# Finishing the last token tile's MLA query and key heads on GpSimd instead of VectorE, with a handover semaphore for the sums of squares

A Trainium2 kernel in raw Bass, reviewed for correctness before it was run.

## The reference

~~~python
import math
import jax, jax.numpy as jnp
from jax import lax
import numpy as np
D_MODEL = 1024
BATCH = 1
SEQ = 1024
DEPTH = 1
CHUNK = 64
Q_BLOCK = 128
EPS = 1e-6
MIX_WIDTH = D_MODEL
SB_HEAD_DIM = 64
SB_HEADS = (MIX_WIDTH // 2) // SB_HEAD_DIM
SB_WIDTH = SB_HEADS * SB_HEAD_DIM
MLA_V = 64
MLA_HEADS = (MIX_WIDTH - SB_WIDTH) // MLA_V
MLA_WIDTH = MLA_HEADS * MLA_V
MLA_NOPE = 64
MLA_ROPE = 32
MLA_Q_RANK = 384
MLA_KV_RANK = 256
ROPE_THETA = 10000.0
IN_SPLITS = (SB_WIDTH, SB_WIDTH, SB_WIDTH, MLA_Q_RANK, MLA_KV_RANK, MLA_ROPE)
IN_WIDTH = sum(IN_SPLITS)
MEM_TOKENS = 256
MEM_HEADS = 4
MEM_HEAD_DIM = D_MODEL // MEM_HEADS
N_GROUPS = 4
EXPERTS_PER_GROUP = 4
N_EXPERTS = N_GROUPS * EXPERTS_PER_GROUP
EXPERT_TOP_K = 2
EXPERT_FF = 512
kernel_name = "hybrid_stickbreak_mla_mem_hmoe_layer"
def rms_norm(x, g):
    xf = x.astype(jnp.float32)
    y = xf * lax.rsqrt(jnp.mean(xf * xf, axis=-1, keepdims=True) + EPS)
    return (y * g.astype(jnp.float32)).astype(x.dtype)
def rope_tables(positions, rot_dim, dtype):
    half = rot_dim // 2
    inv_freq = ROPE_THETA ** (-(jnp.arange(half, dtype=jnp.float32) * 2.0 / rot_dim))
    ang = positions.astype(jnp.float32)[..., None] * inv_freq
    return jnp.cos(ang).astype(dtype), jnp.sin(ang).astype(dtype)
def apply_rope(x, cos, sin):
    half = x.shape[-1] // 2
    x1, x2 = x[..., :half], x[..., half:]
    return jnp.concatenate([x1 * cos - x2 * sin, x2 * cos + x1 * sin], axis=-1)
def stick_breaking_attention(q, k, v):
    S, dh = q.shape[2], q.shape[3]
    scale = dh ** -0.5
    outs = []
    for qb in range(S // Q_BLOCK):
        q0 = qb * Q_BLOCK
        L = q0 + Q_BLOCK
        z = jnp.einsum('bhqd,bhkd->bhqk', q[:, :, q0:L], k[:, :, :L]).astype(jnp.float32) * scale
        t_idx = q0 + jnp.arange(Q_BLOCK)[:, None]
        s_idx = jnp.arange(L)[None, :]
        past = s_idx < t_idx
        log_fail = jnp.where(past, jax.nn.log_sigmoid(-z), 0.0)
        between = lax.cumsum(log_fail, axis=3, reverse=True) - log_fail
        w = jnp.where(past, jnp.exp(jax.nn.log_sigmoid(z) + between), 0.0)
        outs.append(jnp.einsum('bhqk,bhkd->bhqd', w.astype(v.dtype), v[:, :, :L]))
    return jnp.concatenate(outs, axis=2)
def chunk_causal_attention(q, k, v):
    S, dk = q.shape[2], q.shape[3]
    scale = dk ** -0.5
    outs = []
    for qb in range(S // Q_BLOCK):
        q0 = qb * Q_BLOCK
        L = q0 + Q_BLOCK
        s = jnp.einsum('bhqd,bhkd->bhqk', q[:, :, q0:L], k[:, :, :L]).astype(jnp.float32) * scale
        t_chunk = (q0 + jnp.arange(Q_BLOCK))[:, None] // CHUNK
        s_chunk = jnp.arange(L)[None, :] // CHUNK
        s = jnp.where(s_chunk <= t_chunk, s, -jnp.inf)
        p = jax.nn.softmax(s, axis=-1)
        outs.append(jnp.einsum('bhqk,bhkd->bhqd', p.astype(v.dtype), v[:, :, :L]))
    return jnp.concatenate(outs, axis=2)
def setup_inputs(seed: int = 0) -> dict:
    key = jax.random.key(seed)
    ks = jax.random.split(key, 40)
    f32 = jnp.float32
    def w(i, shape, fan_in):
        return jax.random.normal(ks[i], shape, f32) * (fan_in ** -0.5)
    def gain(i, n):
        return 1.0 + 0.05 * jax.random.normal(ks[i], (n,), f32)
    x = jax.random.normal(ks[0], (BATCH, SEQ, D_MODEL), f32)
    mem = jax.random.normal(ks[1], (BATCH, MEM_TOKENS, D_MODEL), f32)
    offsets = jax.random.randint(ks[2], (BATCH, 1), 0, 4096, dtype=jnp.int32)
    positions = offsets + jnp.arange(SEQ, dtype=jnp.int32)[None, :]
    return {
        "x": x,
        "mem": mem,
        "positions": positions,
        "norm_mix_g": gain(3, D_MODEL),
        "w_in": w(4, (D_MODEL, IN_WIDTH), D_MODEL),
        "mla_q_norm_g": gain(5, MLA_Q_RANK),
        "w_uq": w(6, (MLA_Q_RANK, MLA_HEADS * (MLA_NOPE + MLA_ROPE)), MLA_Q_RANK),
        "mla_kv_norm_g": gain(7, MLA_KV_RANK),
        "w_ukv": w(8, (MLA_KV_RANK, MLA_HEADS * (MLA_NOPE + MLA_V)), MLA_KV_RANK),
        "mla_qn_g": gain(9, MLA_NOPE),
        "mla_qr_g": gain(10, MLA_ROPE),
        "mla_kn_g": gain(11, MLA_NOPE),
        "mla_kr_g": gain(12, MLA_ROPE),
        "sb_out_g": gain(13, SB_WIDTH),
        "mla_out_g": gain(14, MLA_WIDTH),
        "w_o": w(15, (MIX_WIDTH, D_MODEL), MIX_WIDTH),
        "norm_mem_g": gain(16, D_MODEL),
        "mem_src_g": gain(17, D_MODEL),
        "w_mq": w(18, (D_MODEL, D_MODEL), D_MODEL),
        "w_mkv": w(19, (D_MODEL, 2 * D_MODEL), D_MODEL),
        "mem_qhead_g": gain(20, MEM_HEAD_DIM),
        "mem_khead_g": gain(21, MEM_HEAD_DIM),
        "w_mo": w(22, (D_MODEL, D_MODEL), D_MODEL),
        "norm_moe_g": gain(23, D_MODEL),
        "w_group": w(24, (D_MODEL, N_GROUPS), D_MODEL),
        "b_group": 0.01 * jax.random.normal(ks[25], (N_GROUPS,), f32),
        "w_router": w(26, (D_MODEL, N_EXPERTS), D_MODEL),
        "b_router": 0.01 * jax.random.normal(ks[27], (N_EXPERTS,), f32),
        "w_gate": w(28, (N_EXPERTS, D_MODEL, EXPERT_FF), D_MODEL),
        "w_up": w(29, (N_EXPERTS, D_MODEL, EXPERT_FF), D_MODEL),
        "w_down": w(30, (N_EXPERTS, EXPERT_FF, D_MODEL), EXPERT_FF),
    }
def reference(x, mem, positions, norm_mix_g, w_in, mla_q_norm_g, w_uq, mla_kv_norm_g, w_ukv,
              mla_qn_g, mla_qr_g, mla_kn_g, mla_kr_g, sb_out_g, mla_out_g, w_o,
              norm_mem_g, mem_src_g, w_mq, w_mkv, mem_qhead_g, mem_khead_g, w_mo,
              norm_moe_g, w_group, b_group, w_router, b_router, w_gate, w_up, w_down):
    B, S, D = x.shape
    cos, sin = rope_tables(positions, MLA_ROPE, x.dtype)
    h = x
    for _ in range(DEPTH):
        hn = rms_norm(h, norm_mix_g)
        proj = hn @ w_in
        cuts = list(np.cumsum(IN_SPLITS)[:-1])
        sb_q, sb_k, sb_v, c_q, c_kv, k_rope = jnp.split(proj, cuts, axis=-1)
        to_heads = lambda t: t.reshape(B, S, SB_HEADS, SB_HEAD_DIM).transpose(0, 2, 1, 3)
        sb = stick_breaking_attention(to_heads(sb_q), to_heads(sb_k), to_heads(sb_v))
        sb = sb.transpose(0, 2, 1, 3).reshape(B, S, SB_WIDTH)
        q = (rms_norm(c_q, mla_q_norm_g) @ w_uq).reshape(B, S, MLA_HEADS, MLA_NOPE + MLA_ROPE)
        kv = (rms_norm(c_kv, mla_kv_norm_g) @ w_ukv).reshape(B, S, MLA_HEADS, MLA_NOPE + MLA_V)
        q_nope = rms_norm(q[..., :MLA_NOPE], mla_qn_g)
        q_rope = rms_norm(q[..., MLA_NOPE:], mla_qr_g)
        k_nope = rms_norm(kv[..., :MLA_NOPE], mla_kn_g)
        v_mla = kv[..., MLA_NOPE:]
        k_rope = rms_norm(k_rope, mla_kr_g)
        q_rope = apply_rope(q_rope, cos[:, :, None], sin[:, :, None])
        k_rope = apply_rope(k_rope, cos, sin)
        q_full = jnp.concatenate([q_nope, q_rope], axis=-1)
        k_full = jnp.concatenate(
            [k_nope, jnp.broadcast_to(k_rope[:, :, None], (B, S, MLA_HEADS, MLA_ROPE))], axis=-1)
        mla = chunk_causal_attention(q_full.transpose(0, 2, 1, 3), k_full.transpose(0, 2, 1, 3),
                                     v_mla.transpose(0, 2, 1, 3))
        mla = mla.transpose(0, 2, 1, 3).reshape(B, S, MLA_WIDTH)
        mixed = jnp.concatenate([rms_norm(sb, sb_out_g), rms_norm(mla, mla_out_g)], axis=-1)
        h = h + mixed @ w_o
        hq = rms_norm(h, norm_mem_g)
        mn = rms_norm(mem, mem_src_g)
        mq = rms_norm((hq @ w_mq).reshape(B, S, MEM_HEADS, MEM_HEAD_DIM), mem_qhead_g)
        mkv = (mn @ w_mkv).reshape(B, MEM_TOKENS, 2, MEM_HEADS, MEM_HEAD_DIM)
        mk = rms_norm(mkv[:, :, 0], mem_khead_g)
        mv = mkv[:, :, 1]
        sc = jnp.einsum('bshd,bmhd->bhsm', mq, mk).astype(jnp.float32) * (MEM_HEAD_DIM ** -0.5)
        p = jax.nn.softmax(sc, axis=-1).astype(mv.dtype)
        mo = jnp.einsum('bhsm,bmhd->bshd', p, mv).reshape(B, S, D)
        h = h + mo @ w_mo
        t = rms_norm(h, norm_moe_g).reshape(B * S, D)
        g_prob = jax.nn.softmax((t @ w_group).astype(jnp.float32) + b_group.astype(jnp.float32), axis=-1)
        g_idx = jnp.argmax(g_prob, axis=-1)
        g_w = jnp.take_along_axis(g_prob, g_idx[:, None], axis=-1)
        e_logits = ((t @ w_router).astype(jnp.float32) + b_router.astype(jnp.float32)
                    ).reshape(-1, N_GROUPS, EXPERTS_PER_GROUP)
        e_logits = jnp.take_along_axis(e_logits, g_idx[:, None, None], axis=1)[:, 0]
        e_prob = jax.nn.softmax(e_logits, axis=-1)
        top_p, top_i = lax.top_k(e_prob, EXPERT_TOP_K)
        weights = g_w * top_p / jnp.sum(top_p, axis=-1, keepdims=True)
        expert_id = g_idx[:, None] * EXPERTS_PER_GROUP + top_i
        gates = jnp.sum(jax.nn.one_hot(expert_id, N_EXPERTS, dtype=jnp.float32) * weights[..., None],
                        axis=1).astype(t.dtype)
        moe = jnp.zeros_like(t)
        for e in range(N_EXPERTS):
            he = jax.nn.silu(t @ w_gate[e]) * (t @ w_up[e])
            moe = moe + gates[:, e:e + 1] * (he @ w_down[e])
        h = h + moe.reshape(B, S, D)
    return h
_drawn_inputs = setup_inputs
def setup_inputs(seed=0):
    import zlib
    import numpy as np
    out = dict(_drawn_inputs(seed))
    spreads = {}
    factors = {'mla_qr_g': 2.835,
     'mla_kr_g': 3.291,
     'norm_mem_g': 8.0,
     'mem_src_g': 5.296,
     'mem_qhead_g': 8.0,
     'mem_khead_g': 8.0,
     'b_group': 47.807,
     'b_router': 58.6,
     'norm_moe_g': 7.026}
    for name, (base, spread) in spreads.items():
        noise = np.random.default_rng([zlib.crc32(name.encode()), seed]).standard_normal(out[name].shape)
        drawn = base * np.exp(spread * noise) if base else spread * noise
        out[name] = __import__('jax').numpy.asarray(drawn.astype(out[name].dtype))
    for name, factor in factors.items():
        out[name] = (out[name] * factor).astype(out[name].dtype)
    return out
~~~

## The kernel before

This version passed the check below.

Parts that the change does not touch are left out, as marked.

~~~python
import math
import numpy as np
import concourse.bass as bass
from concourse import mybir
from contextlib import ExitStack
F32 = mybir.dt.float32
F32R = mybir.dt.float32r
BF16 = mybir.dt.bfloat16
I32 = mybir.dt.int32
ACT = mybir.ActivationFunctionType
ALU = mybir.AluOpType
AX = mybir.AxisListType
P = 128
SEQ, DM, MEM = 1024, 1024, 256
T, DC, MT = SEQ // P, DM // P, MEM // P
EPS = 1e-6
HEADS, HD = 8, 64
PAIRS = HEADS // 2
NOPE, ROPE = 64, 32
QK = NOPE + ROPE
HALF = ROPE // 2
QR, KVR = 384, 256
SBW = HEADS * HD
MLA0 = 3 * SBW
MLAW = QR + KVR + ROPE
THETA = 10000.0
MH, MHD = 4, 256
NG, EG = 4, 4
NE, FF = NG * EG, 512
FC = FF // P
GRP = 4
UNITS = {"sb": [(p, g) for g in (1, 0) for p in range(PAIRS)], "mla": [(p, g) for g in (0, 1) for p in range(PAIRS)]}
N_UNITS = 2 * PAIRS
ROWS = 2 * GRP
SLOTS = (2 * SEQ) // P + NE
TAB = SLOTS + 2
PARTS = 4
BIG = 64.0
class Steps:
    def __init__(self, eng, own):
        self.eng, self.own, self.counts, self.last = eng, own, {}, None
    def __call__(self, ins, sem=None):
# ... lines 43 to 45 left out
        self.last = (sem, self.counts[sem.name])
    def settle(self):
        self.eng.wait_ge(*self.last)
def blocks(kind, u):
    return GRP * (UNITS[kind][u][1] + 1)
GROUPS = (("w_v", 2 * SBW, SBW), ("w_q", 0, SBW), ("w_k", SBW, SBW), ("w_cq", MLA0, QR), ("w_ckv", MLA0 + QR, KVR + ROPE),
          ("w_mk0", 0, 512), ("w_mk1", 512, 512), ("w_mv0", 1024, 512), ("w_mv1", 1536, 512))
IN_GROUPS = 5
MO = len(GROUPS)
N_PRODUCTS = (T,) * IN_GROUPS + (MT, MT, 4, 4, 2 * DC)
PRODUCTS = [(g, i) for g, n in enumerate(N_PRODUCTS) for i in range(n)]
FIRST_OF = [PRODUCTS.index((g, 0)) for g in range(len(N_PRODUCTS))] + [len(PRODUCTS)]
COPIED_BY = ("dve", "act", "dve", "act", "act", "act", "act", "dve", "dve", "act")
ORDER = [*range(T)]
FIRST = {"sb": 1, "mla": 0}
# ... lines 61 to 64 left out
ROW_STEPS = {("sb", 8): {-1: (0, 1), 0: (2,), 2: (3,), 3: (4,), 4: (5,), 5: (6,), 6: (7,)},
# ... lines 66 to 69 left out
SCORE_STEPS = {("sb", 8): {0: (2, 3), 3: (4, 5), 5: (6, 7)},
# ... lines 71 to 135 left out
def moe_layer(nc, x, mem, positions, norm_mix_g, w_in, mla_q_norm_g, w_uq, mla_kv_norm_g, w_ukv,
# ... lines 137 to 139 left out
    ROUNDS = transposition_rounds()
    ROUND = {key: i for i, (key, _) in enumerate(ROUNDS)}
    LAST = {(kind, u): ROUND[kind, u, blocks(kind, u) - 1, 1] for kind in ("sb", "mla") for u in range(N_UNITS)}
    EMPTIED = []
# ... lines 144 to 148 left out
    mkT_dram = nc.dram_tensor("mkT_spill", [P, DC * MEM], F32).ap()
    mvo_dram = nc.dram_tensor("mv_times_w_mo_spill", [P, DC * DM], F32).ap()
    v_dram = nc.dram_tensor("value_rows_behind_a_zero_row", [SEQ + 1, SBW], F32).ap()
    tn_dram = nc.dram_tensor("tn_rows", [SEQ, DM], F32).ap()
    ctx = ExitStack()
    with ctx:
        def sem(name):
            return ctx.enter_context(nc.semaphore(name))
        def small(name, shape, dt=F32):
            return ctx.enter_context(nc.sbuf_tensor(name, shape, dt))
        ARENA = 50720
# ... lines 160 to 164 left out
        psum = ctx.enter_context(nc.psum_tensor("psum", [P, 8, 512], F32))
# ... lines 166 to 178 left out
        XIN = 4
# ... lines 180 to 201 left out
        FAILS = 6
# ... lines 203 to 327 left out
        m2 = singles[:, 1:2]
        m2_last = mst[:, 2 * T:2 * T + 2]
        rt2 = singles[:, 2:3]
        STRIP = 32
        wr_all = small("wr", [P, DC * (NG + NE) + STRIP - NG - NE])
        wr = wr_all[:, 0:DC * (NG + NE)].rearrange("p (a b) -> p a b", a=DC)
        strips = rtmp[:, 0, :]
        choose = rtmp[:, 1, 0:NG + NE]
        br = small("br", [P, NG + NE])
        lg = small("lg", [P, T, NG + NE])
# ... lines 338 to 343 left out
        slotf = small("slotf", [P, SLOTS])
        posk = small("posk", [P, 2, T], I32)
        adr = small("adr", [P, 2, 2 * T], I32)
        adrf = small("adrf", [P, 2, 2 * T])
        tokf = small("tokf", [P, T])
        tok1 = small("tok1", [P, T])
        thr = small("thr", [P, T - 1])
        nums = small("nums", [P, 2 * NE], I32)
        eidt = small("eidt", [P, SLOTS], I32)
        newt = small("newt", [P, SLOTS], I32)
        ends_i = small("ends_i", [P, NE], I32)
        idx_all = over("idx_all", I32, 9216, TAB, 2)
        idx = small("idx", [P, 2], I32)
        share = cut(9304, TAB)
        share_high = over("share_high", F32R, 9344, 2 * T)[:, :]
# ... lines 359 to 376 left out
        s_rr = sem("rstd_ready")
        s_xn = sem("input_tile_normed")
        s_t = sem("transposition_bank_full")
        s_te = {"act": sem("transposition_bank_emptied_by_act"), "dve": sem("transposition_bank_emptied_by_dve")}
        s_hh = sem("normed_input_high_ready")
        s_mkn = sem("mem_k_normed")
        s_spill = sem("mem_k_spilled")
        s_vspill = sem("mem_v_times_w_mo_spilled")
        s_wmo = [sem(f"w_mo_loaded{h}") for h in range(MH)]
        s_mk1 = sem("mem_k_reloaded")
        s_vw = sem("value_rows_written")
        s_va = sem("values_moved_by_a_row")
        s_vd = sem("value_differences_ready")
        s_pr = sem("projection_product")
        s_pc = {"act": sem("projection_copied_by_act"), "dve": sem("projection_copied_by_dve")}
        s_s = sem("sb_scores_full")
        s_f = sem("sb_fail_ready")
        s_fm = sem("sb_fail_masked")
        s_w = sem("sb_weights_ready")
        s_pv = sem("sb_value_product")
        s_o = sem("sb_output_copied")
        s_wuq = sem("w_uq_loaded")
        s_cr = sem("mla_down_rstd")
        s_red = sem("mla_squares_summed")
        s_p3 = sem("mla_up_product")
        s_q3 = sem("mla_up_copied")
        s_qkf = sem("mla_heads_ready")
        s_ms = sem("mla_scores_full")
        s_nb = sem("mla_maximum_ready")
        s_e = sem("mla_exp_ready")
        s_pn = sem("mla_probabilities_ready")
        s_mpv = sem("mla_value_product")
        s_mo = sem("mla_output_copied")
        s_wo = sem("w_o_loaded")
        s_wmq = [sem(f"w_mq_loaded{c}") for c in range(DC)]
        s_woh = sem("w_o_high_ready")
        s_wol = sem("w_o_rest_ready")
        s_wqh = sem("w_mq_high_ready")
        s_wql = sem("w_mq_rest_ready")
        s_mvo = [sem(f"mvo_reloaded{i}") for i in range(4)]
        s_mvh = sem("mvo_high_ready")
        s_mvl = sem("mvo_rest_ready")
        s_moeg = sem("moe_gain_loaded")
        s_x = [sem(f"x_tile_loaded{i}") for i in range(2)]
        s_mxh = sem("mix_high_ready")
        s_mxl = sem("mix_rest_ready")
        s_mxq = sem("mix_squared")
        s_msq = sem("mixed_squares")
        s_om = sem("mix_product")
        s_h1 = sem("half_of_mix_added")
        s_h1q = sem("h1_mean_square")
        s_hth1 = sem("h1T_high_ready")
        s_mph = sem("mem_probs_high_ready")
        s_msc = sem("mem_scores_full")
        s_mnb = sem("mem_maximum_ready")
# ... lines 432 to 485 left out
        GAINS = 11
        FIRST_ROWS = 16 * T
# ... lines 488 to 507 left out
        def _(sp):
# ... lines 509 to 581 left out
            sp.wait_ge(s_pr, len(PRODUCTS))
            sp.dma_start(w_q, chunks(w_uq, 0, HEADS * QK)).then_inc(s_wuq, 16)
            for k in range(2):
                for half in range(2):
                    sp.dma_start(w_kv[k][half], w_ukv[rows(k), 512 * half:512 * half + 512]).then_inc(s_wuq, 16)
            sp.wait_ge(s_o, N_UNITS)
            sp.dma_start(wo_raw[:, :, :], chunks(w_o, 0, DM)).then_inc(s_wo, 16)
            for h in range(HEADS):
                sp.wait_ge(s_ms, ROWS * (PAIRS + h // 2 + 1))
                sp.dma_start(wmq_raw[:, h, :], w_mq[rows(h), :]).then_inc(s_wmq[h], 16)
            def load_x(j):
# ... lines 593 to 641 left out
        def _(pool):
            do = Steps(pool, s_pool)
            INV = (np.float32(THETA) ** (-(np.arange(HALF, dtype=np.float32) * np.float32(2.0) / np.float32(ROPE)))).astype(np.float32)
            do(pool.memset(ident[:, :], 0.0))
            do(pool.memset(ones[:, :], 1.0))
            for j in range(HALF):
                do(pool.memset(invf[:, j:j + 1], float(INV[j])))
            do.settle()
            do(pool.affine_select(out=ident[:, :], in_=ident[:, :], compare_op=ALU.not_equal, fill=1.0,
                                  base=0, pattern=[[-1, P]], channel_multiplier=1))
            do(pool.affine_select(out=before[:, :], in_=ones[:, :], compare_op=ALU.is_gt, fill=0.0,
                                  base=0, pattern=[[1, P]], channel_multiplier=-1))
            do(pool.iota(nums[:, 0:NE], pattern=[[1, NE]], base=0, channel_multiplier=0))
            do(pool.iota(nums[:, NE:NE + T - 1], pattern=[[P, T - 1]], base=P, channel_multiplier=0))
            do(pool.iota(nums[:, NE + T:NE + 2 * T], pattern=[[P, T]], base=0, channel_multiplier=1))
            do(pool.iota(eidt[:, :], pattern=[[1, SLOTS]], base=0, channel_multiplier=0))
            do.settle()
            do(pool.tensor_copy(tie4[:, :], nums[:, 0:EG]))
            do(pool.tensor_copy(thr[:, :], nums[:, NE:NE + T - 1]))
            do(pool.tensor_copy(tokf[:, :], nums[:, NE + T:NE + 2 * T]))
            do(pool.tensor_copy(slotf[:, :], eidt[:, :]))
            do.settle()
            do(pool.tensor_scalar(tok1[:, :], tokf[:, :], 1.0, None, ALU.add))
            do(pool.tensor_scalar(tie4[:, :], tie4[:, :], -1.0, float(EG), ALU.mult, ALU.add))
            do(pool.tensor_scalar(pad_row[:, :], tokf[:, 0:1], float(SEQ + 1), None, ALU.add))
            do(pool.memset(v_ahead[0:1, 0, :], 0.0))
            do(pool.memset(tiny[:, :], 0.0), s_const)
            for n in range(ROWS * N_UNITS):
                u, r, a = row("sb", n)
                t = GRP * UNITS["sb"][u][1] + r
                block_ = f_sb[:, n % FAILS, t * P:(t + 1) * P]
                pool.wait_ge(s_f, n + 1)
                pool.affine_select(out=block_, in_=block_, compare_op=ALU.is_gt, fill=1.0, base=0,
                                   pattern=[[-1, P]], channel_multiplier=1).then_inc(s_fm, 1)
            pool.wait_ge(s_qkf, T)
            whole = rtmp[:, 4, :].bitcast(I32)
            do(pool.iota(whole, pattern=[[1, P]], base=0, channel_multiplier=0))
            do.settle()
            do(pool.tensor_copy(lane, whole), s_lane)
            do(pool.tensor_copy(slot_no, whole[:, 0:TAB]), s_lane)
            pool.wait_ge(s_idx, 1)
            pool.wait_ge(s_tnd, 16 * T)
            pool.wait_ge(s_ys, FIRST_ROWS)
            def pick(column, n):
                pool.tensor_copy(idx[:, 0:n], idx_all[:, column, 0:n].rearrange("p a b -> p (a b)")).then_inc(s_ic, 1)
            def fetch(token):
                pool.indirect_dma_start(out=xg, out_offset=None, in_=tn_dram,
                                        in_offset=bass.IndirectOffsetOnAxis(ap=token, axis=0)).then_inc(s_xg, 16)
            def add_rows():
                pool.indirect_dma_start(out=out2, out_offset=bass.IndirectOffsetOnAxis(ap=idx[:, 1:2], axis=0),
                                        in_=ysb, in_offset=None, bounds_check=SEQ - 1, oob_is_err=False,
                                        compute_op=ALU.add).then_inc(s_ya, 16)
            fetch(idx_all[:, 0, 0:1])
            pool.wait_ge(s_xt, 2)
            fetch(idx_all[:, 1, 0:1])
            pool.wait_ge(s_plan, 1)
            n_slots = pool.value_load(ends_i[0:1, NE - 1:NE], min_val=NE, max_val=SLOTS - 1)
            pool.sem_inc(s_yf, 1)
            with pool.Fori(0, n_slots) as s:
                column = pool.snap(s + 2)
                pool.wait_ge(s_xt, 2 * s + 4)
                pick(bass.ds(column, 1), 2)
# ... lines 704 to 717 left out
        def _(act):
# ... lines 719 to 726 left out
            def squares(n):
# ... lines 728 to 731 left out
                do(act.activation(junk_b[:, 0:DM], tile_in(n), ACT.Square, scale=DM ** -0.5,
                                  accum_out=ms[:, n:n + 1]), s_sq)
                do.settle()
            def tile_in(n):
                return xin[:, n % XIN, :] if n < T else mem_in[:, n - T, :]
# ... lines 737 to 757 left out
            def mean_square(src, n, to):
                do(act.activation(junk_b[:, 0:n], src, ACT.Square, scale=n ** -0.5, accum_out=mst[:, to:to + 1]))
                do.settle()
            def down_taken(g, i):
                src = product_of(g, i)
# ... lines 763 to 765 left out
                else:
                    mean_square(src[:, 0:KVR], KVR, T + i)
                    mean_square(src[:, KVR:KVR + ROPE], ROPE, 2 * T + i)
                    do(act.activation(cn_kv[:, i % 2, :], src[:, 0:KVR], ACT.Copy))
                    do(act.activation(kr_all[:, i, :], src[:, KVR:KVR + ROPE], ACT.Copy), s_pc["act"])
# ... lines 771 to 874 left out
            def take(n):
                u, r, a = row("sb", n)
                L = P * (GRP * UNITS["sb"][u][1] + r + 1)
# ... lines 878 to 881 left out
                do(act.activation(f_sb[:, n % FAILS, 0:L], src, ACT.Sigmoid, scale=-(HD ** -0.5)), s_f)
            def spread(kind, bufs, u, j, a, s_done):
                i = ROUND[kind, u, j, a]
                k = round_number(kind, u, j, a)
# ... lines 886 to 934 left out
            for i in range(T):
                if i < T:
# ... lines 937 to 939 left out
                    if i >= 2:
                        act.wait_ge(s_red, i - 1)
                    if i >= 3:
                        act.wait_ge(s_t, ROUND[("kf", i - 3, 1)] + 1)
                    for half in range(2):
                        hs = slice(4 * half, 4 * half + 4)
# ... lines 946 to 952 left out
                if i < T:
                    act.wait_ge(s_p3, 2 * i + 2)
                    if i >= 3:
                        act.wait_ge(s_t, ROUND[("qf", i - 3, 1)] + 1)
                    for half in range(2):
                        hs = slice(4 * half, 4 * half + 4)
# ... lines 959 to 963 left out
            def exps(n):
                u, r, a = row("mla", n)
                L = P * (GRP * UNITS["mla"][u][1] + r + 1)
# ... lines 967 to 981 left out
            attention("mla", pT_sb, s_mpv, exps)
            def wide(key2, dst, sem_=None):
                for half in range(2):
                    i = ROUND[(*key2, half)]
                    act.wait_ge(s_t, i + 1)
                    do(act.activation(dst[:, 4 * half:4 * half + 4, :].rearrange("p a b -> p (a b)"), bank(i % 2), ACT.Copy),
                       sem_ if sem_ is not None else s_te["act"])
            def mean_square_of(j, to, sem_):
                do(act.activation(junk_b[:, 0:DM].rearrange("p (a b) -> p a b", a=DC), mixT[:, :, tile_of(j)],
                                  ACT.Square, scale=DM ** -0.5, accum_out=to), sem_)
# ... lines 992 to 1126 left out
        def _(dve):
            do = Steps(dve, s_dve)
            def one(ins, sem_=None):
                do(ins, sem_)
                do.settle()
            def rsqrt(y, v, sem_=None):
                n = v.shape[-1]
                w = nwt[:, 0:n]
# ... lines 1135 to 1184 left out
            def angles():
# ... lines 1186 to 1195 left out
                TWO_PI = (6.28125, 0.0019350051879882812, 3.019916e-07)
                for part in TWO_PI:
                    one(dve.scalar_tensor_tensor(out=ang, in0=tmp, scalar=-part, in1=ang, op0=ALU.mult, op1=ALU.add))
                PI = float(np.nextafter(np.float32(math.pi), np.float32(0)))
                def wrap(v, w, sem_=None):
                    one(dve.tensor_scalar(w, v, PI, -2 * math.pi, ALU.is_gt, ALU.mult))
                    one(dve.tensor_tensor(v, v, w, ALU.add))
# ... lines 1203 to 1235 left out
            for i in range(T):
                taken(2, i, kT[:, i % 4, 512 * (i // 4):512 * (i // 4) + 512])
                if i == 0:
                    dve.wait_ge(s_va, 32)
                do(dve.tensor_tensor(v_sb[:, i, :], v_ahead[:, i, :], v_sb[:, i, :], ALU.subtract), s_vd)
                if i == 1:
                    weight_rest(3)
# ... lines 1243 to 1250 left out
            dve.wait_ge(s_gain, 16 * GAINS)
            do(dve.memset(gk96[NOPE:QK, 0:1], 1.0))
            do(dve.tensor_tensor(gk96[0:NOPE, 0:1], gk96[0:NOPE, 0:1], gk96[0:NOPE, 1:2], ALU.mult))
            one(dve.tensor_tensor(gmh[:, 0:2], gmh[:, 0:2], gmh[:, 2:4], ALU.mult))
            dve.wait_ge(*copied(FIRST_OF[IN_GROUPS + 2] - 1))
            one(dve.tensor_scalar(mst[:, :], mst[:, :], EPS, None, ALU.add))
            rsqrt(rst[:, :], mst[:, :])
            for j in range(MT):
                c = slice(3 * T + MH * j, 3 * T + MH * j + MH)
                kv = k_raw[:, j, :].rearrange("p (a b) -> p a b", a=MH)
                do(dve.tensor_tensor(kv, kv, rst[:, c].unsqueeze(2).to_broadcast([P, MH, MHD]), ALU.mult), s_mkn)
            one(dve.tensor_copy(crst[:, :], rst[:, 0:3 * T]), s_cr)
            weight_rest(8)
            def mem_values_taken(g):
# ... lines 1265 to 1269 left out
            dve.wait_ge(s_rot, 2)
            one(dve.tensor_tensor(kr_all, kr_all, crst[:, 2 * T:3 * T].unsqueeze(2).to_broadcast([P, T, ROPE]), ALU.mult))
            one(dve.tensor_tensor(kr_all, kr_all, gk96[:, NOPE:QK].unsqueeze(1).to_broadcast([P, T, ROPE]), ALU.mult))
            rotate(kr_all, cos[:, :, :], sin[:, :, :])
            one(dve.tensor_copy(posf[:, :], pos_i[:, :]), s_cr)
            mem_values_taken(8)
            def out_rows(kind, u, s_prod, s_copied, chunk0):
                p, g = UNITS[kind][u]
                dve.wait_ge(s_prod, prod_count(kind, u))
                dst, src = mixT[:, chunk0 + p, 512 * g:512 * (g + 1)], bank(6 + u % 2)
                if kind == "sb":
                    last = v_lastT[:, p, GRP * g:GRP * g + GRP].unsqueeze(2).to_broadcast([P, GRP, P])
                    do(dve.tensor_tensor(dst.rearrange("p (a b) -> p a b", a=GRP), src.rearrange("p (a b) -> p a b", a=GRP),
                                         last, ALU.add), s_copied)
                else:
                    do(dve.tensor_copy(dst, src), s_copied)
            dve.wait_ge(s_te["act"], EMPTIED[ROUND["last_values", 0, 0]][1])
            for n in range(ROWS * N_UNITS):
                u, r, a = row("sb", n)
                L = P * (GRP * UNITS["sb"][u][1] + r + 1)
                dve.wait_ge(s_fm, n + 1)
                before_ = u - 1 if last_row("sb", r) else u - 2
                if n == ROWS:
                    dve.wait_ge(s_pr, len(PRODUCTS))
                if before_ >= 0:
                    dve.wait_ge(s_t, LAST["sb", before_] + 1)
                do(dve.tensor_tensor_scan(w_row(u, r, a)[:, 0:L][:, ::-1], f_sb[:, n % FAILS, 0:L][:, ::-1],
                                          tiny.to_broadcast([P, L]), 1.0, ALU.mult, ALU.add), s_w)
                if u >= 2 and n % ROWS == 1:
                    if u == 2:
                        dve.wait_ge(s_vspill, 16 * DC)
                    out_rows("sb", u - 2, s_pv, s_o, 0)
            for u in range(N_UNITS - 2, N_UNITS):
                out_rows("sb", u, s_pv, s_o, 0)
            do.settle()
            do(dve.memset(mixT[:, 0:PAIRS, 0:1], 0.0))
            def head_roots(t):
                dve.wait_ge(s_q3, 2 * t + 2)
                do(dve.tensor_reduce(mst[:, 8:16], sq_q[:, t % 2, :, 0:NOPE], AX.X, ALU.add))
                do(dve.tensor_reduce(mst[:, 16:24], sq_q[:, t % 2, :, NOPE:QK], AX.X, ALU.add))
                one(dve.tensor_reduce(mst[:, 24:32], sq_k[:, t % 2, :, :], AX.X, ALU.add), s_red)
                do(dve.tensor_scalar(mst[:, 8:16], mst[:, 8:16], 1.0 / NOPE, EPS, ALU.mult, ALU.add))
                do(dve.tensor_scalar(mst[:, 16:24], mst[:, 16:24], 1.0 / ROPE, EPS, ALU.mult, ALU.add))
                one(dve.tensor_scalar(mst[:, 24:32], mst[:, 24:32], 1.0 / NOPE, EPS, ALU.mult, ALU.add))
                rsqrt(rst[:, 8:32], mst[:, 8:32])
            def heads_made(t):
                qf, kf = qfs[t % 3], kfs[t % 3]
                def spread(c, n):
                    return rst[:, c:c + HEADS].unsqueeze(2).to_broadcast([P, HEADS, n])
                rope = qf[:, :, NOPE:QK]
                do(dve.tensor_tensor(qf[:, :, 0:NOPE], qf[:, :, 0:NOPE], spread(8, NOPE), ALU.mult))
                do(dve.tensor_tensor(kf[:, :, 0:NOPE], kf[:, :, 0:NOPE], spread(24, NOPE), ALU.mult))
                one(dve.tensor_tensor(rope, rope, spread(16, ROPE), ALU.mult))
                one(dve.tensor_tensor(rope, rope, gq96[:, NOPE:QK].unsqueeze(1).to_broadcast([P, HEADS, ROPE]), ALU.mult))
                rotate(rope, cos[:, t, :].unsqueeze(1).to_broadcast([P, HEADS, HALF]),
                       sin[:, t, :].unsqueeze(1).to_broadcast([P, HEADS, HALF]))
                do(dve.tensor_copy(kf[:, :, NOPE:QK], kr_all[:, t, :].unsqueeze(1).to_broadcast([P, HEADS, ROPE])), s_qkf)
            for t in range(T - 1):
                head_roots(t)
                heads_made(t)
            def maximum(n):
                u, r, a = row("mla", n)
                L = P * (GRP * UNITS["mla"][u][1] + r + 1)
                src = scores_of("mla", n)
                dve.wait_ge(s_ms, n + 1)
                one(dve.memset(src[0:64, L - 64:L], -1e30))
                one(dve.tensor_reduce(mx[:, n % 4:n % 4 + 1], src[:, 0:L], AX.X, ALU.max))
                do(dve.tensor_scalar(nb[:, n % 4:n % 4 + 1], mx[:, n % 4:n % 4 + 1], -(QK ** -0.5), None, ALU.mult), s_nb)
            def scale_rows(n):
                u, r, a = row("mla", n)
                L = P * (GRP * UNITS["mla"][u][1] + r + 1)
                dve.wait_ge(s_e, n + 1)
                one(dve.reciprocal(ri[:, n % 4:n % 4 + 1], rs[:, n % 4:n % 4 + 1]))
                probs = p_row(u, r, a)[:, 0:L]
                do(dve.tensor_scalar(probs, probs, ri[:, n % 4:n % 4 + 1], None, ALU.mult), s_pn)
            def w_o_rest(u):
                for c in range(2 * (u - PAIRS), 2 * (u - PAIRS) + 2):
                    dve.wait_ge(s_woh, c + 1)
                    do(dve.scalar_tensor_tensor(out=wo_split[1][:, c, :], in0=wo_raw[:, c, :], scalar=gmix[:, c:c + 1],
                                                in1=wo_split[0][:, c, :].bitcast(F32), op0=ALU.mult, op1=ALU.subtract), s_wol)
            def maxima(n):
                L = P * (row("mla", n)[1] + 1)
                src = psum[:, 2 + n % 4:4 + n % 4, :]
                both = slice(n % 4, n % 4 + 2)
                dve.wait_ge(s_ms, n + 2)
                one(dve.memset(src[0:64, :, L - 64:L], -1e30))
                one(dve.tensor_reduce(mx[:, both], src[:, :, 0:L], AX.X, ALU.max))
                dve.tensor_scalar(nb[:, both], mx[:, both], -(QK ** -0.5), None, ALU.mult).then_inc(s_nb, 2)
            def scale_both(n):
                both = slice(n % 4, n % 4 + 2)
                dve.wait_ge(s_e, n + 2)
                one(dve.reciprocal(ri[:, both], rs[:, both]))
                for k in (n, n + 1):
                    u, r, a = row("mla", k)
                    probs = p_row(u, r, a)[:, 0:P * (r + 1)]
                    do(dve.tensor_scalar(probs, probs, ri[:, k % 4:k % 4 + 1], None, ALU.mult), s_pn)
            for n in range(0, ROWS * PAIRS, 2):
                maxima(n)
                if n % ROWS >= 2:
                    scale_both(n - 2)
                if n % ROWS == ROWS - 2:
                    scale_both(n)
                    if n // ROWS == 0:
                        head_roots(T - 1)
                    if n // ROWS == 1:
                        heads_made(T - 1)
                if n >= 2 * ROWS and n % ROWS == 0:
                    out_rows("mla", n // ROWS - 2, s_mpv, s_mo, 4)
            for n in range(ROWS * PAIRS, ROWS * N_UNITS):
                maximum(n)
                if n % ROWS >= 1:
                    scale_rows(n - 1)
                if n % ROWS == ROWS - 1:
                    scale_rows(n)
                if n % ROWS == 1:
                    out_rows("mla", n // ROWS - 2, s_mpv, s_mo, 4)
                if n >= ROWS * (PAIRS + 2) and n % ROWS == 3:
                    w_o_rest(n // ROWS - 2)
            def rest(s, part, steps):
                n = (DC if part < 2 else FC) // PARTS
                for c in steps:
                    k = slice(n * c, n * c + n)
                    dve.wait_ge(s_hi[part], PARTS * s + c + 1)
                    ins = dve.tensor_tensor(split[part][1][:, k, :], stage[part][:, k, :],
                                            split[part][0][:, k, :].bitcast(F32), ALU.subtract)
                    if c % 2:
                        ins.then_inc(s_lo[part], 1)
            def tile_of(j):
                return slice(ORDER[j] * P, (ORDER[j] + 1) * P)
            def turned_rest(key, dst, ready, n):
                for half in range(2):
                    i = ROUND[(*key, half)]
                    dve.wait_ge(ready, 2 * n + half + 1)
                    v = slice(4 * half, 4 * half + 4)
                    do(dve.tensor_tensor(dst[1][:, v, :], bank(i % 2).rearrange("p (a b) -> p a b", a=4),
                                         dst[0][:, v, :].bitcast(F32), ALU.subtract), s_te["dve"])
            def mix_rest(j):
                dve.wait_ge(s_mxh, j + 1)
                do(dve.tensor_tensor(mix_of(1, j), mixT[:, :, tile_of(j)], mix_of(0, j).bitcast(F32), ALU.subtract), s_mxl)
            def mixed_squares(j):
                dve.wait_ge(s_mxq, j + 1)
                do(dve.tensor_reduce(mix_sum, mix_sqs[min(j, 1)].rearrange("p (g c) t -> p g t c", g=2), AX.X, ALU.add), s_msq)
            def part_bank(n):
                return out_pair(n).rearrange("p (a b) -> p a b", a=DC)
# ... lines 1414 to 1420 left out
            for j in range(T):
# ... lines 1422 to 1424 left out
                dve.wait_ge(s_t, i_ + 1)
                one(dve.tensor_scalar(st2[:, :], bank(i_ % 2)[:, 0:2], 1.0 / SBW, EPS, ALU.mult, ALU.add), s_te["dve"])
                rsqrt(r2[:, :], st2[:, :])
                if j + 1 < T:
# ... lines 1429 to 1441 left out
                do(dve.scalar_tensor_tensor(out=wmq_split[1][:, j, :], in0=wmq_raw[:, j, :], scalar=ghq[:, j:j + 1],
                                            in1=wmq_split[0][:, j, :].bitcast(F32), op0=ALU.mult, op1=ALU.subtract), s_wql)
            r1, r1sq = rst[:, 0:T], rst[:, T:2 * T]
            def query_scale(j):
                dve.wait_ge(s_mqo, 2 * j + 2)
                one(dve.tensor_scalar(v4[:, :], m4[:, :], r1sq[:, j:j + 1], EPS, ALU.mult, ALU.add))
                rsqrt(sc[:, :], v4[:, :])
                one(dve.tensor_scalar(sc[:, :], sc[:, :], r1[:, j:j + 1], MHD ** -0.5, ALU.mult, ALU.mult))
# ... lines 1450 to 1453 left out
            def moe_input(j):
                dve.wait_ge(s_h2q, j + 1)
                one(dve.tensor_scalar(m2[:, :], m2[:, :], EPS, None, ALU.add))
                rsqrt(rt2[:, :], m2[:, :])
                if j + 1 < T:
# ... lines 1459 to 1629 left out
            def rows_rest(s):
                for half in range(2):
                    v = slice(4 * half, 4 * half + 4)
                    dve.wait_ge(s_xh, 2 * s + 1 + half)
                    dve.tensor_tensor(xT[1][:, v, :], bank(half).rearrange("p (a b) -> p a b", a=4),
                                      xT[0][:, v, :].bitcast(F32), ALU.subtract).then_inc(s_xl, 1)
            rest(0, 1, (0,))
            rows_rest(0)
# ... lines 1638 to 1642 left out
            with dve.Fori(0, n_slots) as s:
# ... lines 1644 to 1651 left out
                for half in range(2):
                    v = slice(2 * half, 2 * half + 2)
                    dve.wait_ge(s_hth, 2 * s + 1 + half)
                    dve.tensor_tensor(hTe[1][:, v, :], bank(5 - 2 * half)[:, 0:2 * P].rearrange("p (a b) -> p a b", a=2),
                                      hTe[0][:, v, :].bitcast(F32), ALU.subtract).then_inc(s_htl, 1)
                    if half == 0:
                        rows_rest(s + 1)
# ... lines 1659 to 1662 left out
        def _(pe):
# ... lines 1664 to 1669 left out
            def turn(key, blocks):
# ... lines 1671 to 1676 left out
                mm.then_inc(s_t, 1)
            def product(dst, pairs_, sem_=None):
                n = len(pairs_)
                for i, (a, b) in enumerate(pairs_):
                    mm = pe.matmul(dst, a, b, start=(i == 0), stop=(i == n - 1))
                if sem_ is not None:
                    mm.then_inc(sem_, 1)
            def halves(pair_, lhs, rhs, sem_, n=DC):
                for half in range(2):
                    product(bank(2 * pair_ + half), [(lhs(k), rhs(k, half)) for k in range(n)],
                            sem_ if half else None)
            def split_product(dst, n, lhs, rhs, sem_=None, ks=None, ready=None):
                for k in (range(n) if ks is None else ks):
                    if ready is not None:
# ... lines 1691 to 1693 left out
                if sem_ is not None:
                    mm.then_inc(sem_, 1)
            def project(g, i, ks=range(DC)):
                m = FIRST_OF[g] + i
# ... lines 1698 to 1786 left out
            def attention(kind, rows, bufs, s_full, s_free, s_ready, s_prod, s_copied, scores, value, between):
# ... lines 1788 to 1798 left out
                def score(u, ks):
                    p, g = UNITS[kind][u]
                    rows_ = [(ROWS * u + k, *row(kind, ROWS * u + k)[1:]) for k in ks]
                    L = P * (GRP * g + rows_[0][1] + 1)
# ... lines 1803 to 1807 left out
                    if kind == "mla" and last == ROWS * PAIRS + ROWS - 2:
                        pe.wait_ge(s_te["act"], EMPTIED[ROUND["qf", T - 1, 1]][1])
                    for at in range(0, L, 512):
                        for n, r, a in rows_:
# ... lines 1812 to 1824 left out
                for u in range(N_UNITS):
                    g, nj, steps = UNITS[kind][u][1], blocks(kind, u), plan(SCORE_STEPS, kind, u)
                    if -1 in steps:
                        scores_at(u + 1, steps[-1])
                    pe.wait_ge(s_ready, ROWS * (u + 1))
                    for j in range(nj):
                        r0 = max(0, j - GRP * g)
# ... lines 1832 to 1838 left out
                        if kind == "mla" and late_heads(u, j):
                            pe.wait_ge(s_qkf, T)
                            turn_up(late_heads(u, j), T - 1)
                        if j in steps:
# ... lines 1843 to 1863 left out
            pe.wait_ge(s_o, N_UNITS)
            pe.wait_ge(s_f, 8 * HEADS)
            pe.wait_ge(s_wuq, 80)
            def turn_up(kind, i):
# ... lines 1868 to 1870 left out
            for i in range(T):
                at = slice(i * P, (i + 1) * P)
                if i >= 1:
                    pe.wait_ge(s_q3, 2 * i - 1)
                for half in range(2):
                    product(bank(6 + half), [(cT[:, 3 + k, at], w_kv[k][half]) for k in range(2)],
                            s_p3 if half else None)
                if i >= 2:
                    pe.wait_ge(s_qkf, i - 1)
                    turn_up("kf", i - 2)
                if i >= 1:
                    pe.wait_ge(s_q3, 2 * i)
                for half in range(2):
                    product(bank(4 + half)[:, 0:4 * QK],
# ... lines 1885 to 1888 left out
            def last_tile_but_one(i):
                if i == 0:
                    pe.wait_ge(s_qkf, T - 1)
                    turn_up("kf", T - 2)
                    pe.wait_ge(s_q3, 2 * T)
                if i == 1:
                    turn_up("qf", T - 2)
            pe.wait_ge(s_te["act"], EMPTIED[ROUND[("qf", GRP - 1, 1)]][1])
            attention("mla", p_row, pT_sb, s_ms, s_e, s_pn, s_mpv, s_mo,
                      lambda p, a, t: (mqT_h[0:QK, 2 * p + a, t * P:(t + 1) * P], lambda b, e: mkT_h[0:QK, 2 * p + a, b:e]),
                      lambda p, a, j: v_mla[:, j, P * p + HD * a:P * p + HD * a + HD], last_tile_but_one)
            def split_half(dst, n, lhs, w, cols, ks, sem_=None, ready=None):
                for k in ks:
                    if ready is not None:
# ... lines 1903 to 1906 left out
                if sem_ is not None:
                    mm.then_inc(sem_, 1)
            def turn_tile(kind, j):
                at = slice(ORDER[j] * P, (ORDER[j] + 1) * P)
                for half in range(2):
                    turn((kind, j, half), [mixT[:, 4 * half + c, at] for c in range(4)])
            first, second = slice(0, 512), slice(512, 1024)
            pe.wait_ge(s_e, 8 * HEADS)
            for j in range(T):
                pe.wait_ge(s_mxl, j + 1)
# ... lines 1917 to 1934 left out
            def split_done(kind, j, half):
                pe.wait_ge(s_te["dve"], EMPTIED[ROUND[(kind, j, half)]][1])
            def whole(pair_, lhs, w, sem_, kind, j, ready=None, last=range(4, DC), first_sem=None):
                split_done(kind, j, 0)
                split_half(bank(2 * pair_), DC, lhs, w, first, range(4), None, ready)
# ... lines 1940 to 2092 left out
_INS = ["x", "mem", "positions", "norm_mix_g", "w_in", "mla_q_norm_g", "w_uq", "mla_kv_norm_g", "w_ukv",
# ... lines 2094 to 2096 left out
def kernel(**inputs):
# ... lines 2098 to 2103 left out
    for name in _INS:
        a = _np.ascontiguousarray(inputs[name])
        arrays[f"in_{name}"] = a
        args.append(nc.dram_tensor(f"in_{name}", a.shape, _mybir.dt.from_np(a.dtype), kind="ExternalInput").ap())
    out = nc.dram_tensor("layer_out", (1, SEQ, DM), F32, kind="ExternalOutput").ap()
# ... lines 2109 to 2112 left out
~~~

## The change

The last tile's head RMS norms and rotary embedding used to run on VectorE between attention rows, where they delayed maxima and probability scaling. GpSimd is idle at that point. VectorE now only reduces the squares, right after the first pair of row maxima, and signals `s_hsum`. GpSimd then computes the reciprocal roots by bit trick and three Newton steps, scales and rotates the heads, and supplies the eighth `s_qkf` increment that TensorE already waits for.

~~~diff
--- before.py
+++ after.py
@@ -400,8 +400,9 @@
         s_red = sem("mla_squares_summed")
         s_p3 = sem("mla_up_product")
         s_q3 = sem("mla_up_copied")
         s_qkf = sem("mla_heads_ready")
+        s_hsum = sem("last_tile_squares_summed")
         s_ms = sem("mla_scores_full")
         s_nb = sem("mla_maximum_ready")
         s_e = sem("mla_exp_ready")
         s_pn = sem("mla_probabilities_ready")
@@ -672,8 +673,51 @@
                 block_ = f_sb[:, n % FAILS, t * P:(t + 1) * P]
                 pool.wait_ge(s_f, n + 1)
                 pool.affine_select(out=block_, in_=block_, compare_op=ALU.is_gt, fill=1.0, base=0,
                                    pattern=[[-1, P]], channel_multiplier=1).then_inc(s_fm, 1)
+            def last_heads():
+                t = T - 1
+                qf, kf, sq = qfs[t % 3], kfs[t % 3], t % 2
+                rope = qf[:, :, NOPE:QK]
+                a, b = rope[:, :, 0:HALF], rope[:, :, HALF:ROPE]
+                ab, ba, keep = (rtmp[:, i, :].rearrange("p (h c) -> p h c", h=HEADS) for i in range(3))
+                def spread(c, n):
+                    return rst[:, c:c + HEADS].unsqueeze(2).to_broadcast([P, HEADS, n])
+                def of_tile(v):
+                    return v[:, t, :].unsqueeze(1).to_broadcast([P, HEADS, HALF])
+                pool.wait_ge(s_q3, 2 * T)
+                do(pool.tensor_copy(kf[:, :, NOPE:QK], kr_all[:, t, :].unsqueeze(1).to_broadcast([P, HEADS, ROPE])))
+                pool.wait_ge(s_hsum, 1)
+                for c, n in ((8, NOPE), (16, ROPE), (24, NOPE)):
+                    do(pool.tensor_scalar(mst[:, c:c + 8], mst[:, c:c + 8], 1.0 / n, EPS, ALU.mult, ALU.add))
+                do.settle()
+                v, y, w = mst[:, 8:32], rst[:, 8:32], nwt[:, 8:32]
+                do(pool.tensor_scalar(y.bitcast(I32), v.bitcast(I32), -0.5, float(0x5F3759DF), ALU.mult, ALU.add))
+                do.settle()
+                for k in range(3):
+                    do(pool.tensor_tensor(w, y, y, ALU.mult))
+                    do.settle()
+                    do(pool.tensor_tensor(w, w, v, ALU.mult))
+                    do.settle()
+                    do(pool.tensor_scalar(w, w, -0.5, 1.5, ALU.mult, ALU.add))
+                    do.settle()
+                    do(pool.tensor_tensor(y, y, w, ALU.mult))
+                    do.settle()
+                do(pool.tensor_tensor(rope, rope, spread(16, ROPE), ALU.mult))
+                do(pool.tensor_tensor(kf[:, :, 0:NOPE], kf[:, :, 0:NOPE], spread(24, NOPE), ALU.mult))
+                do(pool.tensor_tensor(qf[:, :, 0:NOPE], qf[:, :, 0:NOPE], spread(8, NOPE), ALU.mult))
+                do.settle()
+                do(pool.tensor_tensor(rope, rope, gq96[:, NOPE:QK].unsqueeze(1).to_broadcast([P, HEADS, ROPE]), ALU.mult))
+                do.settle()
+                do(pool.tensor_tensor(ab, a, of_tile(sin), ALU.mult))
+                do(pool.tensor_tensor(ba, b, of_tile(sin), ALU.mult))
+                do(pool.tensor_tensor(keep, a, of_tile(cos), ALU.mult))
+                do.settle()
+                do(pool.tensor_tensor(a, keep, ba, ALU.subtract))
+                do(pool.tensor_tensor(keep, b, of_tile(cos), ALU.mult))
+                do.settle()
+                do(pool.tensor_tensor(b, keep, ab, ALU.add), s_qkf)
+            last_heads()
             pool.wait_ge(s_qkf, T)
             whole = rtmp[:, 4, :].bitcast(I32)
             do(pool.iota(whole, pattern=[[1, P]], base=0, channel_multiplier=0))
             do.settle()
@@ -1302,13 +1346,15 @@
             for u in range(N_UNITS - 2, N_UNITS):
                 out_rows("sb", u, s_pv, s_o, 0)
             do.settle()
             do(dve.memset(mixT[:, 0:PAIRS, 0:1], 0.0))
-            def head_roots(t):
+            def head_sums(t, sem_):
                 dve.wait_ge(s_q3, 2 * t + 2)
                 do(dve.tensor_reduce(mst[:, 8:16], sq_q[:, t % 2, :, 0:NOPE], AX.X, ALU.add))
                 do(dve.tensor_reduce(mst[:, 16:24], sq_q[:, t % 2, :, NOPE:QK], AX.X, ALU.add))
-                one(dve.tensor_reduce(mst[:, 24:32], sq_k[:, t % 2, :, :], AX.X, ALU.add), s_red)
+                one(dve.tensor_reduce(mst[:, 24:32], sq_k[:, t % 2, :, :], AX.X, ALU.add), sem_)
+            def head_roots(t):
+                head_sums(t, s_red)
                 do(dve.tensor_scalar(mst[:, 8:16], mst[:, 8:16], 1.0 / NOPE, EPS, ALU.mult, ALU.add))
                 do(dve.tensor_scalar(mst[:, 16:24], mst[:, 16:24], 1.0 / ROPE, EPS, ALU.mult, ALU.add))
                 one(dve.tensor_scalar(mst[:, 24:32], mst[:, 24:32], 1.0 / NOPE, EPS, ALU.mult, ALU.add))
                 rsqrt(rst[:, 8:32], mst[:, 8:32])
@@ -1364,16 +1410,14 @@
                     probs = p_row(u, r, a)[:, 0:P * (r + 1)]
                     do(dve.tensor_scalar(probs, probs, ri[:, k % 4:k % 4 + 1], None, ALU.mult), s_pn)
             for n in range(0, ROWS * PAIRS, 2):
                 maxima(n)
+                if n == 0:
+                    head_sums(T - 1, s_hsum)
                 if n % ROWS >= 2:
                     scale_both(n - 2)
                 if n % ROWS == ROWS - 2:
                     scale_both(n)
-                    if n // ROWS == 0:
-                        head_roots(T - 1)
-                    if n // ROWS == 1:
-                        heads_made(T - 1)
                 if n >= 2 * ROWS and n % ROWS == 0:
                     out_rows("mla", n // ROWS - 2, s_mpv, s_mo, 4)
             for n in range(ROWS * PAIRS, ROWS * N_UNITS):
                 maximum(n)
~~~

## The check

The check is the build for the chip, then a run in the instruction-level simulator with its race detector on. The run must end, and the outputs must be finite and agree with the reference within bounds. The ways it can end:

A. it passes
B. a data race: two accesses to the same memory (SBUF, PSUM or DRAM) that nothing orders, a PSUM bank conflict among them
C. a semaphore race: a wait that different increments can meet, or an increment or clear that is not ordered with a wait and can change what the wait sees
D. deadlock or hang: instructions wait on each other for ever, whether the build finds the cycle, the simulator stops, or the run times out
E. NaN or inf turns up in an output or on the way
F. wrong values: finite, but they differ from the reference by more than the check allows
G. a read of memory that was never written or still holds another tile's data, or an access out of bounds
H. the build refuses the kernel: no space, an operand or instruction that the hardware rules do not allow, or a check of the builder such as low-precision accumulation
I. the chip stops the program with an error

## The review, before the run

**Handover of the sums.** VectorE writes `mst[:, 8:32]` with three reduces, and only the third increments `s_hsum`. GpSimd reads all 24 columns after `pool.wait_ge(s_hsum, 1)`. This relies on VectorE completing in order. The passing kernel already relies on that: `rest` increments `s_lo` on every second instruction only.

**`rst` and `nwt` reuse.** VectorE last reads `rst[:, 8:32]` in `heads_made(T - 2)`. `maxima(0)` then settles on `s_dve`, and `head_sums` comes after that, so `s_hsum` follows those reads. VectorE's next visible `rsqrt` is in the mix loop, long after TensorE has waited for `s_qkf` = 8. `nwt` is wide enough, because `rsqrt(rst[:, :], mst[:, :])` covers 3T + MH·MT = 32 columns.

**`rtmp`.** Planes 0 to 2 hold 128 = 8·16 floats each, matching `whole`, a P-wide plane. VectorE's last rotation is settled before `s_hsum`. Plane 4 is written later by GpSimd itself.

**Head buffers.** Tile 7 uses `kfs[1]` and `qfs[1]`, last used by tile 4. For i = 7, ScalarE waits for the transpositions of "kf" 4 and "qf" 4 before it copies. `pool.wait_ge(s_q3, 2 * T)` inherits both waits. The early copy of `kr_all` into `kf` is therefore ordered. VectorE's writes of `kr_all` are ordered through `s_red`, which ScalarE waited on.

**`s_qkf` counts.** VectorE adds 7 and GpSimd adds 1, making 8. Waits at up to 7 mean tiles 0 to 6. GpSimd cannot add before `s_hsum`, which VectorE raises after its own seventh increment. The increment from a second engine therefore cannot stand in for a VectorE one. GpSimd's own wait for T counts its own increment, issued earlier.

**`s_red`.** Its total falls from 8 to 7. The visible wait is `act.wait_ge(s_red, i - 1)`, at most 6. A hidden wait for 8 would hang.

**Deadlock.** `head_sums(T - 1, s_hsum)` waits for `s_q3` = 16 at n = 0. ScalarE reaches 16 from products and transpositions issued in TensorE's tile loop and from `s_red` = 6. It needs nothing from VectorE beyond `maxima(0)`. TensorE's wait for `s_qkf` = T depends only on GpSimd, which depends on those two signals.

**Order inside GpSimd.** Each RAW pair has a `do.settle()` between. The unsettled pair `a = keep - ba` then `keep = b * cos` is write-after-read on the same partitions of one engine. The Trainium skill's "GPSIMD Engine Reference" warns about reads of partitions another core wrote; every access here stays in its own partition. The last addition carries `s_qkf`, and all earlier head writes are settled.

**Legality.** All operands are in SBUF, with no PSUM access from GpSimd. Shapes of the head operands are [128, 8, 16], [128, 8, 32] and [128, 8, 64], with zero-step broadcasts.

**Numerics.** The order is scale by 1/n, add EPS, then root. The Newton update `y*(1.5 - 0.5*v*y*y)` is right, and three steps take a few percent of error below fp32 rounding. Integer rounding of the seed is negligible. Rotation gives x1·cos − x2·sin and x2·cos + x1·sin, as in the reference.

**Least trusted place.** VectorE program order used to put `heads_made(T - 1)` before `out_rows("mla", 0)` and the later scaling. That order is gone. If `mixT` chunk 4 shared bytes with `cos`, `sin` or `rtmp`, a race would appear. `kfs[1]` and `qfs[1]` could not share them even before, since TensorE transposes tile 7 after VectorE could have written that chunk. Later overwrites (`wmq_raw` after `s_ms` ≥ 40, `w_o_rest` from unit 6) follow TensorE's waits on tile 7. No visible line shows an overlap.

Chances: A 83%, B 7%, C 3%, D 2%, E 0.5%, F 2%, G 0.5%, H 1.5%, I 0.5%.

Forecast: A

## The result

The version failed with a data race.

~~~text
RaceCondition: Single-core race (core 0)
WRITE(rtmp) without proper synchronization with prior op READ(rtmp) which is Pool instruction #127, but this WRITE is only synchronized with Pool instructions through #126.
Prior Instruction I-765 :  PL TensorTensor wait:S[pool_own]>=56 out=[dt.float32@arena_set+42048:[[50720, 128], [96, 8], [1, 16]]] in=[dt.float32@rtmp_set+256:[[640, 128], [1, 128]], dt.float32@rtmp_set+128:[[640, 128], [1, 128]]] op=AluOpType.subtract  update:S[pool_own]++1
Current Instruction I-766 :  PL TensorTensor out=[dt.float32@rtmp_set+256:[[640, 128], [1, 128]]] in=[dt.float32@arena_set+42064:[[50720, 128], [96, 8], [1, 16]], dt.float32@cos_set+112:[[128, 128], [0, 8], [1, 16]]] op=AluOpType.mult  update:S[pool_own]++1
~~~

## The repair

A later version passed the same check. Against the failing version:

~~~diff
--- before.py
+++ after.py
@@ -707,21 +707,21 @@
                 do(pool.tensor_tensor(qf[:, :, 0:NOPE], qf[:, :, 0:NOPE], spread(8, NOPE), ALU.mult))
                 do.settle()
                 do(pool.tensor_tensor(rope, rope, gq96[:, NOPE:QK].unsqueeze(1).to_broadcast([P, HEADS, ROPE]), ALU.mult))
                 do.settle()
                 do(pool.tensor_tensor(ab, a, of_tile(sin), ALU.mult))
                 do(pool.tensor_tensor(ba, b, of_tile(sin), ALU.mult))
                 do(pool.tensor_tensor(keep, a, of_tile(cos), ALU.mult))
                 do.settle()
                 do(pool.tensor_tensor(a, keep, ba, ALU.subtract))
-                do(pool.tensor_tensor(keep, b, of_tile(cos), ALU.mult))
+                do(pool.tensor_tensor(b, b, of_tile(cos), ALU.mult))
                 do.settle()
-                do(pool.tensor_tensor(b, keep, ab, ALU.add), s_qkf)
+                do(pool.tensor_tensor(b, b, ab, ALU.add), s_qkf)
             last_heads()
             pool.wait_ge(s_qkf, T)
             whole = rtmp[:, 4, :].bitcast(I32)
             do(pool.iota(whole, pattern=[[1, P]], base=0, channel_multiplier=0))
             do.settle()
             do(pool.tensor_copy(lane, whole), s_lane)
             do(pool.tensor_copy(slot_no, whole[:, 0:TAB]), s_lane)
             pool.wait_ge(s_idx, 1)
             pool.wait_ge(s_tnd, 16 * T)
~~~

## Why

The fault is an unordered write-after-read on one scratch plane inside `last_heads`. GpSimd computes the rotation with three scratch planes of `rtmp`: `ab`, `ba` and `keep`, which are planes 0, 1 and 2. After the settled group that fills them come two instructions with nothing between them:

`do(pool.tensor_tensor(a, keep, ba, ALU.subtract))`

`do(pool.tensor_tensor(keep, b, of_tile(cos), ALU.mult))`

The first reads `keep`; the second overwrites it with the next product. One `do.settle()` stands before the pair and the next one stands after it.

The addresses in the message name exactly this pair. A row of `rtmp` is 640 floats, five planes of 128. `rtmp_set+256` is plane 2, `keep`, and `rtmp_set+128` is plane 1, `ba`. The offset `cos_set+112` is 7·16, the row of tile T - 1 with HALF = 16. The two arena addresses differ by 16, as `a` and `b` do.

The semaphore value can be counted from the code. The steps before the mask loop that carry no other semaphore number 2 + 16 + 2 + 4 + 4 + 3 + 1 = 32. In `last_heads` there follow 1 copy, 3 scalings, 1 seed, 3·4 Newton steps, 3 scalings of the heads, 1 gain and 3 rotation products, 24 in all. That makes 56, which is the `wait:S[pool_own]>=56` printed on the subtraction. The subtraction itself is increment 57. The second instruction prints no wait, so the latest thing it is known to follow is the filling of `keep`. The tool says the same in its own numbering: synchronized through #126, while the reader is #127. Being next in GpSimd's queue did not count as ordering for this detector.

The repair removes the reuse. `do(pool.tensor_tensor(b, b, of_tile(cos), ALU.mult))` puts the second product in place in `b`. It no longer touches `keep`, and `a` and `b` are separate column ranges of `rope`, so the pair shares no written bytes and needs no wait. The earlier reader of `b`, the product into `ba`, was already behind a settle. `do(pool.tensor_tensor(b, b, ab, ALU.add), s_qkf)` follows from that: the product now lives in `b`, and `keep` still holds `a*cos`. The sum is still b·cos + a·sin.

This cures the hazard rather than hiding it, because the conflicting write no longer exists. It also adds no wait. A `do.settle()` between the two original lines should order them as well, at the cost of one more wait (not run).

The repair leaves `s_hsum`, `head_sums`, the dropped `s_red` increment, the move of the eighth `s_qkf` increment to GpSimd and the use of `rst` and `nwt` unchanged. The repaired version passed with all of them, so they are not part of the fault. What stale or early values the race could have produced was not shown, since the detector stopped the run first.

## On a chip

Probably only the checker objects: the Trainium skill's "GPSIMD Engine Reference" states that each core serves its own 16 partitions and starts the next instruction once its share of the previous one is finished, and this read and write lie on the same partitions. The page's measured hazard is a read of partitions that another core wrote, not this case, and no chip run is shown, so harmlessness is an inference.

## The review in hindsight

The review had the faulty lines in hand and let them go: "The unsettled pair `a = keep - ba` then `keep = b * cos` is write-after-read on the same partitions of one engine." It then closed the point with the hardware rule about partitions that another core wrote. That rule concerns what the silicon does. The question was whether the race detector accepts program order on one engine as ordering, and this was assumed without checking.

The code did not support the assumption. Everywhere else in `last_heads`, two instructions with a conflict on the same bytes have a `do.settle()` between them. That includes write-after-read: `w` is read by the last multiply of one Newton step and rewritten by the first of the next, with a settle between, though that settle also orders the read of `y`. The one exception was the place to distrust. A count of own increments (56 at the settle, 57 for the reader, no wait on the writer) would have shown the gap before any run.

The data race that the review named as its least trusted place was `mixT` chunk 4 overlapping `cos`, `sin` or `rtmp`, for which no printed line gave evidence. Its checks of the cross-engine handover and of `s_qkf` agree with the passing repair.

## What to carry to other kernels

When a sequence moves to an engine with hand-placed waits, list for every scratch buffer each later write as well as each later read, and find the wait between. This detector did not take program order between two GpSimd instructions as ordering, so there a write-after-read on a reused temporary needs a wait or an explicit drain, or a different destination. Writing the product in place, or to a free plane, can remove the conflict without another wait. An argument that the hardware would tolerate the pair does not settle whether the check will.
